# A change to a kernel

A Trainium2 kernel in raw Bass. Each change is traced through the code before it is run; then its result is given, and at the end why.

## The inputs

From the reference program:

~~~python
D_MODEL = 1024
BATCH = 1
SEQ = 1024
DEPTH = 1
DEC_BATCH = 1
DEC_SEQ = 512
PAST_LEN = 128
GRID_W = 64
N_Q_HEADS = 8
N_KV_HEADS = 2
HEAD_DIM = 64
GQA_GROUP = N_Q_HEADS // N_KV_HEADS
ROPE_HALF = HEAD_DIM // 2
ROPE_THETA = 10000.0
Q_BLOCK = 128
N_DN_HEADS = 4
DN_HEAD_DIM = 128
DN_CONV_K = 3
DN_CHUNK = 64
D_FF = 4 * D_MODEL
EPS = 1e-6
ATT_Q = N_Q_HEADS * HEAD_DIM
ATT_KV = N_KV_HEADS * HEAD_DIM
DN_W = N_DN_HEADS * DN_HEAD_DIM
PART_SIZES = [ATT_Q, ATT_KV, ATT_KV, 3 * DN_W, DN_W, 2 * N_DN_HEADS, 2 * N_DN_HEADS, 2 * D_MODEL]
PROJ_WIDTH = sum(PART_SIZES)
SPLIT_IDX = [int(v) for v in np.cumsum(PART_SIZES[:-1])]
kernel_name = "hybrid_gqa_gdn_bidir_encoder"
_drawn_inputs = setup_inputs
def setup_inputs(seed: int = 0) -> dict:
    key = jax.random.key(seed)
    ks = jax.random.split(key, 20)
    f32 = jnp.float32
    def nrm(k, shape, fan_in):
        return jax.random.normal(k, shape, f32) * fan_in ** -0.5
    def gain(k, shape):
        return 1.0 + 0.05 * jax.random.normal(k, shape, f32)
    dt = jnp.exp(jax.random.uniform(ks[8], (DEPTH, 2, N_DN_HEADS), f32,
                                    minval=math.log(1e-3), maxval=math.log(1e-1)))
    return {
        "x_prompt": jax.random.normal(ks[0], (BATCH, SEQ, D_MODEL), f32),
        "x_sample": jax.random.normal(ks[1], (DEC_BATCH, DEC_SEQ, D_MODEL), f32),
        "ln1_pre_g": gain(ks[2], (DEPTH, D_MODEL)),
        "w_in": nrm(ks[3], (DEPTH, D_MODEL, PROJ_WIDTH), D_MODEL),
        "attn_q_norm_g": gain(ks[4], (DEPTH, HEAD_DIM)),
        "attn_k_norm_g": gain(ks[5], (DEPTH, HEAD_DIM)),
        "dn_conv_w": nrm(ks[6], (DEPTH, DN_CONV_K, 3 * DN_W), DN_CONV_K),
        "dn_A_log": jnp.log(jax.random.uniform(ks[7], (DEPTH, 2, N_DN_HEADS), f32, minval=1.0, maxval=16.0)),
        "dn_dt_bias": dt + jnp.log(-jnp.expm1(-dt)),
        "dn_out_norm_g": gain(ks[9], (DEPTH, DN_HEAD_DIM)),
        "w_attn_branch": nrm(ks[10], (DEPTH, ATT_Q, D_MODEL), ATT_Q),
        "w_dn_branch": nrm(ks[11], (DEPTH, DN_W, D_MODEL), DN_W),
        "w_out": nrm(ks[12], (DEPTH, D_MODEL, D_MODEL), D_MODEL),
        "ln1_post_g": gain(ks[13], (DEPTH, D_MODEL)),
        "ln2_pre_g": gain(ks[14], (DEPTH, D_MODEL)),
        "w_ff_in": nrm(ks[15], (DEPTH, D_MODEL, D_FF), D_MODEL),
        "w_ff_out": nrm(ks[16], (DEPTH, D_FF, D_MODEL), D_FF),
        "ln2_post_g": gain(ks[17], (DEPTH, D_MODEL)),
    }
def setup_inputs(seed=0):
    import zlib
    import numpy as np
    out = dict(_drawn_inputs(seed))
    spreads = {}
    factors = {'attn_q_norm_g': 8.0, 'attn_k_norm_g': 8.0}
    for name, (base, spread) in spreads.items():
        noise = np.random.default_rng([zlib.crc32(name.encode()), seed]).standard_normal(out[name].shape)
        drawn = base * np.exp(spread * noise) if base else spread * noise
        out[name] = __import__('jax').numpy.asarray(drawn.astype(out[name].dtype))
    for name, factor in factors.items():
        out[name] = (out[name] * factor).astype(out[name].dtype)
    return out
~~~

## The kernel

This version passes the check below. Parts that the changes do not touch are left out, as marked.

~~~python
from contextlib import ExitStack
import concourse.bass as bass
from concourse import mybir
import numpy as np
F32 = mybir.dt.float32
F32R = mybir.dt.float32r
ACT = mybir.ActivationFunctionType
ALU = mybir.AluOpType
AX = mybir.AxisListType
P = 128
D = 1024
KD = D // P
T0, T1 = 1024, 512
TOK = T0 + T1
NT = TOK // P
SEQS = [(0, T0 // P), (T0 // P, T1 // P)]
NG = TOK // 512
GRID_W = 64
NQH, NKVH, HD = 8, 2, 64
NH, DH = 4, 128
NBA = 4 * NH
# ... lines 22 to 32 left out
def along(ap, axis, n):
    a = ap.unsqueeze(axis)
    shape = list(a.shape)
    shape[axis] = n
    return a.to_broadcast(shape)
# ... lines 38 to 40 left out
class Core:
    def __init__(self, nc, ctx, phase):
        self.nc, self.ctx, self.phase = nc, ctx, phase
        self.sems = []
    def sb(self, name, shape, dt=F32):
        return self.ctx.enter_context(self.nc.sbuf_tensor(name, shape, dt))
    def ps(self, name, shape):
        return self.ctx.enter_context(self.nc.psum_tensor(name, shape, F32))
    def sem(self, name):
        s = self.nc.alloc_semaphore(f"{self.phase}_{name}")
        self.sems.append(s)
        return s
    def sems2(self, name):
        return [self.sem(f"{name}{u}") for u in range(2)]
def end_phase(nc, *cores):
    nc.clear_and_free_semaphores([sem for core in cores for sem in core.sems])
# ... lines 57 to 66 stand in the diff
            sp.dma_start(self.feat[:, u, a:b], io[src].rearrange("(n p) t -> p n t", p=P)[:, :, tok]).then_inc(self.arrived[u], 16)
        sp.dma_start(self.ba[:, u], io["ba_s"][:, tok]).then_inc(self.arrived[u], 16)
# ... lines 69 to 80 left out
def ahead(eng, n, stage1, stage2, early=None, peel=1):
# ... lines 82 to 88 left out
    with eng.Fori(0, n // 2 - peel) as i:
        for u in range(2):
# ... lines 91 to 97 stand in the diff
    Q = 7
# ... lines 99 to 112 left out
    COLS = {"plain": (0, "qkv_s"), "conv": (DQKV_COL, "dqkv_s"), "silu": (DZ_COL, "z_s"), "gate": (GATE_COL, "gate_s")}
    KINDS = ["gate", "gate", "conv", "plain", "conv", "gate", "conv", "gate", "conv", "gate", "conv", "gate", "conv",
             "silu", "silu", "gate", "gate", "plain", "plain"]
    NJ = len(KINDS)
    STEPS = HALVES * NJ
    PAIRS = [(kind, KINDS[:n].count(kind)) for n, kind in enumerate(KINDS)] * HALVES
    CHANGE_HI = {(NJ - 1, 0): (0,), (NJ - 1, 1): (1,), (NJ - 1, 2): (2,), (NJ - 1, 3): (3,), (NJ - 1, 4): (4,), (NJ, 0): (5, 6)}
    CHANGE_LO = {(NJ - 1, 0): (0,), (NJ - 1, 1): (1,), (NJ, 0): (2, 3), (NJ, 1): (4,), (NJ, 2): (5,), (NJ, 4): (6,)}
    with ExitStack() as ctx:
# ... lines 122 to 132 left out
        part = c.sb("proj_part", [P, NB])
        xt = c.sb("x_tok", [P, 4, D])
        taps = c.sb("conv_taps", [P, 3 * NH, 3])
# ... lines 136 to 142 stand in the diff
        acc = c.ps("proj_ps", [P, 2, 4, 512])
# ... lines 144 to 146 left out
        xn_late, turned = xt[:, 2], xt[:, 3]
        junk, gain = spare(xraw[:, T1S]), spare(xraw[:, T2S])
# ... lines 149 to 177 left out
        with nc.Block("project") as block:
            @block.sync
            def _(sp):
# ... lines 181 to 226 left out
                for j in range(STEPS):
# ... lines 228 to 242 left out
                    if j == NJ + 7:
                        sp.wait_ge(s["x_lo"], 2 * Q)
                        sp.wait_ge(s["ba_stored"], 16)
                        for u in range(2):
# ... lines 247 to 252 stand in the diff
                    if j:
# ... lines 254 to 256 left out
            def _(pool):
                pool.memset(mhalf[:], -0.5).then_inc(s["mhalf_done"], 1)
                pool.wait_ge(s["mhalf_done"], 1)
                for t in range(NT):
                    pool.wait_ge(s["squared"], t + 1)
                    pool.tensor_scalar(stat[:, t, 1:2], stat[:, t, 0:1], 1.0 / D, EPS, ALU.mult, ALU.add).then_inc(s["ms_done"], 1)
                    pool.wait_ge(s["ms_done"], t + 1)
                    pool.tensor_tensor(stat[:, t, 2:3], stat[:, t, 1:2], mhalf[:], ALU.pow).then_inc(s["rstd_done"], 1)
                    if t >= HT:
                        pool.wait_ge(s["xn_done"], HT)
                        if t > HT:
                            pool.wait_ge(s["xt_done"], 2 * t)
                        pool.wait_ge(s["rstd_done"], t + 1)
                        pool.tensor_scalar(xn_late, xt[:, t % 2], stat[:, t, 2:3], None, ALU.mult).then_inc(s["xn_late"], 1)
# ... lines 271 to 618 left out
    def all_stored(eng):
        for u in range(2):
# ... lines 621 to 637 stand in the diff
        rot_a = c.sb("rot_a", [P, B, NQK, HD])
        rot_b = c.sb("rot_b", [P, NQK, HD])
# ... lines 640 to 645 left out
# ... lines 646 to 653 stand in the diff
# ... lines 654 to 657 left out
# ... lines 658 to 664 stand in the diff
# ... lines 665 to 705 left out
        def v_part(t, half):
            return v_all[:, :, bass.ds(t, 1), half * HD:(half + 1) * HD].rearrange("p n a d -> p n (a d)")
# ... lines 708 to 721 stand in the diff
                def store(u, t):
                    row = bass.ds(t, 1)
                    sp.wait_ge(s["back_copied"], t * 5 + 4)
                    sp.dma_start(io["dn_s"][row].rearrange("a p n -> p (a n)"),
                                 pack[:, u].rearrange("p a n -> p (a n)")).then_inc(stored[u], 16)
                projected(sp)
                with sp.Fori(0, NT // B - 1) as i:
                    for u in range(B):
                        load(u, i * B + (u + B), i * B + (u + B + 1))
                        store(u, i * B + u)
                for t in range(NT - B, NT):
                    store(t % B, t)
# ... lines 734 to 741 stand in the diff
                    pe.wait_ge(s["v_lo_done"], t + 1)
                    for k in range(6):
                        pe.transpose(ps[:, k // 4, (k % 4) * P:(k % 4 + 1) * P], feat[:, u, k], ident[:])
                    pe.matmul(ps[:, 1, 256:256 + NBA], feat_ba[:, u], fold[:], start=True, stop=True).then_inc(s["qkv_turned"], 1)
                def turn_dn(u, t, n):
                    pe.wait_ge(s["dn_copied"], t + 1)
# ... lines 748 to 771 left out
            def _(act):
# ... lines 773 to 800 left out
                def finish_heads(u, t):
# ... lines 802 to 804 left out
# ... lines 805 to 810 stand in the diff
# ... lines 811 to 817 left out
            @block.vector
# ... lines 819 to 824 stand in the diff
                    dve.tensor_tensor(v_part(t, 1), ps[:, 1, P:2 * P].rearrange("p (n d) -> p n d", d=HD),
                                      f32(v_part(t, 0)), ALU.subtract).then_inc(s["v_lo_done"], 1)
                    dve.wait_ge(s["qk_squared"], t + 1)
# ... lines 828 to 876 left out
                for t in range(NT - B, NT):
                    step(t % B, t, t // B)
            @block.gpsimd
# ... lines 880 to 897 stand in the diff
                    pool.tensor_tensor(rstd[:, u, 1], rstd[:, u, 0], mhalf[:], ALU.pow).then_inc(s["qk_rms"], 1)
                    pool.wait_ge(s["dn_mean"], t + 1)
                    pool.tensor_tensor(dn_rs[:, u, 1], dn_rs[:, u, 0], mhalf[:, 0:2 * NH], ALU.pow).then_inc(s["dn_rs_done"], 1)
# ... lines 901 to 918 left out
                pool.tensor_scalar(alog[:, 1], alog[:, 1], -1.0, None, ALU.mult).then_inc(s["x_done"], 1)
                pool.wait_ge(s["x_done"], 4)
                pool.tensor_tensor(gates[:, G], gates[:, R], along(alog[:, 1], 1, NT), ALU.mult).then_inc(s["x_done"], 1)
    def all_stored(eng):
        for u in range(B):
# ... lines 924 to 930 stand in the diff
# ... lines 931 to 937 left out
    with ExitStack() as ctx:
# ... lines 939 to 946 left out
# ... lines 947 to 957 stand in the diff
# ... lines 958 to 977 left out
            for f in outs:
# ... lines 979 to 991 stand in the diff
                    head = 2 * (it + x // TILES) + u
                    pe.wait_ge(s["expd"], it * TILES + (x + 1))
# ... lines 994 to 1029 left out
            def _(act):
                act.sem_inc(s["expd"], 2)
                def score(it, x):
                    n, j = x // 4, x % 4
                    nk = group[n % NGR][3]
                    act.wait_ge(s["maxed"], it * TILES + (x + 1))
                    act.activation(probs[:, n % 2, j, 0:nk * P], score_ps[:, j % 2, 0:nk // 4].rearrange("p b t -> p (b t)"), ACT.Exp,
                                   bias=neg_max[:, n % 2, j:j + 1], accum_out=row_sum[:, n % NGR, j:j + 1]).then_inc(s["expd"], 1)
                def keys(it, m):
                    act.wait_ge(s["turned"], it * KEYS + (m + 1))
                    act.wait_ge(s["pv_done"], it * KEYS + (m + 1))
                    act.activation(turned_hi[:, m % 4], turn_ps[:, m % 2], ACT.Copy).then_inc(s["hi_done"], 1)
                def copy_out(it, n):
                    act.wait_ge(s["pv_done"], it * KEYS + (first_key[n + 1] + 4))
                    act.activation(o_feat[:, n % 2], out_ps[:, n % 2], ACT.Copy).then_inc(s["o_copied"], 1)
                    if n == 1 and it:
                        store(it - 1)
                def store(it):
                    pair = slice(it * 2, it * 2 + 2)
                    act.wait_ge(s["o_added"], it * NGR + (NGR + 2))
                    act.dma_start(io["at_s"].rearrange("p (t h d) -> p t h d", h=NQH, d=HD)[:, :, pair], attn[:, :, pair]).then_inc(s["stored"], 16)
                schedule(act, score, keys, copy_out, None, None)
                store(TURNS - 1)
                act.wait_ge(s["stored"], 16 * TURNS)
                prepared(act)
            @block.vector
            def _(dve):
                dve.sem_inc(s["lo_done"], 2)
                dve.sem_inc(s["o_scaled"], 2)
                def score(it, x):
                    n, j = x // 4, x % 4
                    dve.wait_ge(s["scored"], it * TILES + (x + 1))
                    dve.tensor_reduce(neg_max[:, n % 2, j:j + 1], score_ps[:, j % 2, 0:group[n % NGR][3] // 4].rearrange("p b t -> p (b t)"),
                                      AX.X, ALU.max, negate=True).then_inc(s["maxed"], 1)
                def keys(it, m):
                    dve.wait_ge(s["hi_done"], it * KEYS + (m + 1))
                    dve.tensor_tensor(turned_lo[:, m % 4], turn_ps[:, m % 2], f32(turned_hi[:, m % 4]), ALU.subtract).then_inc(s["lo_done"], 1)
                def scale_out(it, n):
                    dve.wait_ge(s["expd"], it * TILES + (4 * n + 6))
                    dve.reciprocal(inv_sum[:, n % 2], row_sum[:, n % NGR]).then_inc(s["inverted"], 1)
                    dve.wait_ge(s["inverted"], it * NGR + (n + 1))
                    dve.wait_ge(s["o_turned"], it * NGR + (n + 1))
                    dve.wait_ge(s["o_added"], it * NGR + (n + 1))
                    dve.tensor_tensor(o_tok[:, n % 2], out_ps[:, n % 2].rearrange("p (j d) -> p j d", j=4),
                                      along(inv_sum[:, n % 2], 2, P), ALU.mult).then_inc(s["o_scaled"], 1)
                schedule(dve, score, keys, None, None, scale_out, lead=1)
            @block.gpsimd
            def _(pool):
                pool.sem_inc(s["o_added"], 2)
                for it in range(TURNS):
                    for n in range(NGR):
                        u, q0, k0, nk = group[n]
                        pool.wait_ge(s["o_scaled"], it * NGR + (n + 3))
                        pool.tensor_tensor(attn[:, q0:q0 + 4, it * 2 + u, :],
# ... lines 1084 to 1090 stand in the diff
    W = LV[0]
# ... lines 1092 to 1101 left out
    B = 2
    SLOTS = 8
    with ExitStack() as ctx:
# ... lines 1105 to 1117 left out
        x_m = c.sb("x_m", [P, 2, NH, HALF])
# ... lines 1119 to 1125 stand in the diff
        u_cut = c.sb("u_cut", [P, 2, B, NH, W])
# ... lines 1127 to 1141 left out
        const_in, ones_done, tables_done, split_done, u_in = (c.sem(n) for n in ("const_in", "ones_done", "tables_done", "split_done", "u_in"))
# ... lines 1143 to 1162 left out
        def steps(stages, before=None):
# ... lines 1164 to 1178 left out
        with nc.Block("deltanet") as block:
            @block.sync
            def _(sp):
# ... lines 1182 to 1212 left out
                for d in range(2):
                    for u in range(2):
# ... lines 1215 to 1221 stand in the diff
                        mm = pe.matmul(dst[:, h * width:(h + 1) * width], lhs(h), rhs(h), start=True, stop=True)
# ... lines 1223 to 1333 left out
                def new_out(d, g):
                    pe.wait_ge(s["qk_done"][d], g + 1)
                    pe.wait_ge(s["t_init"][d], min(g + 2, NT))
                    heads(ps[:, d, BA], lambda h: qk_d[:, d, g % FRONT, h], lambda h: v_new[:, d, h]).then_inc(s["o_mm"][d], 1)
                steps([(key_state, 0), (query_state, 0), (turn_r, 1), (solve, 0), (grow_x(0), 1), (new_state, 0), (grow_t(0), 1), (new_out, 0),
                       (gates, FRONT), (grow_x(1), 1), (key_products, FRONT), (grow_t(1), 1), (query_products, FRONT), (grow_x(2), 1), (grow_t(2), 1)])
# ... lines 1340 to 1347 stand in the diff
                def exp_decay(d, g):
# ... lines 1349 to 1404 left out
                    op.then_inc(s["k_dec_done"][d], 1)
# ... lines 1406 to 1412 stand in the diff
                    dve.tensor_copy(exact[:, 2 + d], masks[:, d, FAR])
                dve.tensor_copy(exact[:, 4], ident[:])
# ... lines 1415 to 1518 left out
                steps([(cut_gates, FRONT + 1)] + stages + [(decay_kk, FRONT)])
# ... lines 1520 to 1526 stand in the diff
                        if g == (base if q else -FRONT - 1):
                            for d in range(2):
                                if q:
                                    pool.wait_ge(s["state_ready"][d], base + q)
# ... lines 1531 to 1551 left out
                def spread_r(d, g):
# ... lines 1553 to 1556 left out
                    pool.tensor_tensor(r[:, d, g % 2].rearrange("p h (n w) -> p h n w", w=W), along(inv[:, d, k % 2, g - BATCHES[k][0]], 2, P // W),
# ... lines 1558 to 1564 stand in the diff
    LIVE = 7
    ORDER = [(f, ATTN) for f in range(LIVE)] + [(0, DN)] + [(f, ATTN) for f in range(LIVE, FT)] + [(f, DN) for f in range(1, FT)]
    GROUP = NT // NG
    with ExitStack() as ctx:
# ... lines 1569 to 1571 left out
        part = c.sb("branch_out", [P, LIVE, TOK])
# ... lines 1573 to 1575 left out
        sig = c.sb("gate_sig", [P, 2, TOK])
        dirs = c.sb("dn_dirs", [P, 2, 2, DNW])
# ... lines 1578 to 1584 stand in the diff
        turn_ps = c.ps("branch_turn", [P, 2, 512])
        acc = c.ps("branch_ps", [P, 2, NG, 512])
        at = part[:, LIVE - 4:LIVE].rearrange("p f t -> p (f t)")
# ... lines 1588 to 1594 stand in the diff
            return {0: (), 1: (0, 1, 2, 3)}.get(n, (2 * n, 2 * n + 1) if 2 * n < NT else ())
        with nc.Block("merge") as block:
            @block.sync
            def _(sp):
# ... lines 1599 to 1637 left out
            def _(pool):
                pool.memset(mhalf[:], -0.5).then_inc(s["mhalf_done"], 1)
                pool.wait_ge(s["mhalf_done"], 1)
                def root(t):
                    pool.wait_ge(s["squared"], t + 1)
                    pool.tensor_scalar(stat[:, t % 4, 1], stat[:, t % 4, 0], 1.0 / DH, EPS, ALU.mult, ALU.add).then_inc(s["ms_done"], 1)
                    pool.wait_ge(s["ms_done"], t + 1)
                    pool.tensor_tensor(stat[:, t % 4, 2], stat[:, t % 4, 1], mhalf[:], ALU.pow).then_inc(s["rstd_done"], 1)
                def split(n):
                    pool.wait_ge(w_in[n % 2], 16 * (n // 2 + 1))
                    if n >= 2:
                        pool.wait_ge(s["acc_done"], n - 1)
                    pool.tensor_copy(whi[:, n % 2], raw[:, n % 2]).then_inc(s["w_hi"], 1)
                    pool.wait_ge(s["w_hi"], n + 1)
                    pool.tensor_tensor(wlo[:, n % 2], raw[:, n % 2], f32(whi[:, n % 2]), ALU.subtract).then_inc(s["w_lo"], 1)
                split(0)
                split(1)
                for n in range(1, len(ORDER)):
                    if n + 1 < len(ORDER):
                        split(n + 1)
                    for t in tiles_of(n):
# ... lines 1659 to 1665 stand in the diff
                    for k in range(KB):
                        tr = pe.transpose(turn_ps[:, t % 2, k * P:(k + 1) * P], at[:, t * DNW + k * P:t * DNW + (k + 1) * P], ident[:])
                    tr.then_inc(s["at_turned"], 1)
                def turn_dn(t):
                    pe.wait_ge(s["normed"], t + 1)
# ... lines 1671 to 1696 left out
                for n in range(2, len(ORDER)):
# ... lines 1698 to 1701 left out
# ... lines 1702 to 1708 stand in the diff
                    act.activation(x_hi[:, ATTN, :, t * P:(t + 1) * P], turn_ps[:, t % 2].rearrange("p (k t) -> p k t", k=KB), ACT.Copy).then_inc(s["at_hi"], 1)
                def squares(t):
                    act.wait_ge(s["summed"], t + 1)
                    if t >= 4:
                        act.wait_ge(s["normed"], t - 3)
# ... lines 1714 to 1751 left out
            def _(dve):
# ... lines 1753 to 1761 left out
                    dve.tensor_tensor(osum[:, t % 4].rearrange("p h d -> p (h d)"), dirs[:, t % 2, 0], dirs[:, t % 2, 1], ALU.add).then_inc(s["summed"], 1)
# ... lines 1763 to 1795 left out
                for n in range(2, len(ORDER)):
                    turned = tiles_of(n - 1)
# ... lines 1798 to 1801 left out
                    if turned:
                        dn_low(turned[-1])
                    for t in tiles_of(n):
# ... lines 1805 to 1811 stand in the diff
    wlo = [at(f"wo_lo{k}", kb, [P, D], F32R) for k, kb in enumerate((48, 52, 56, 64, 68, 76, 80, 144))]
# ... lines 1813 to 1819 left out
# ... lines 1820 to 1826 stand in the diff
    names = ("const_in", "mhalf_done", "passed", "w_hi", "w_lo", "m_hi", "m_lo", "products", "post_sq", "post_ms", "post_rstd",
             "post_normed", "h_done", "pre_sq", "pre_ms", "pre_rstd", "pre_normed", "turned", "copied")
# ... lines 1829 to 1836 left out
# ... lines 1837 to 1843 stand in the diff
# ... lines 1844 to 1885 left out
    def turn(pe, u, t):
        pe.wait_ge(s["pre_normed"], t + 1)
        pe.wait_ge(s["copied"], t + 1)
        for k in range(KD):
# ... lines 1890 to 1896 stand in the diff
# ... lines 1897 to 1979 left out
    def vector(dve):
        dve.sem_inc(s["h_done"], 2)
        dve.sem_inc(s["post_normed"], 2)
# ... lines 1983 to 1989 stand in the diff
            dve.scalar_tensor_tensor(halves(h[:, u]), product_banks(u), stat[:, u, 0, 2:3], halves(gains[0][:]),
                                     ALU.mult, ALU.mult).then_inc(s["post_normed"], 1)
# ... lines 1992 to 2024 left out
def ff_in(nc, io, c, follow, seam, acc):
    NJ = DFF // 256
    HALVES = 2
    NB = TOK // (2 * HALVES)
# ... lines 2029 to 2053 left out
    part = c.sb("ff_part", [P, NB])
# ... lines 2055 to 2075 left out
        for n0, n1, after in ((1, NJ // 2 - 2, range(NJ - 4, NJ + 2)), (NJ // 2 + 1, NJ - 1, range(2 * NJ - 2, 2 * NJ))):
# ... lines 2077 to 2085 left out
    def known(j, value):
        return isinstance(j, int) and j == value
# ... lines 2088 to 2246 left out
    def early_sums(dve, n):
# ... lines 2248 to 2254 left out
        else:
# ... lines 2256 to 2263 stand in the diff
            dve.tensor_tensor(stage[:, u, HS3], stage[:, u, H11], stage[:, u, H21], ALU.subtract).then_inc(s["h_sum"], 1)
            dve.wait_ge(s["h_sum"], j * 4 + 1)
            dve.tensor_tensor(stage[:, u, HS2], stage[:, u, HS1], stage[:, u, H11], ALU.subtract).then_inc(s["h_sum"], 1)
# ... lines 2267 to 2273 stand in the diff
            if more and not late:
                weight_sums(dve, 1 - u, j + 1)
            for q in range(Q):
# ... lines 2277 to 2295 left out
                if q == 5:
                    dve.wait_ge(s["product"], count(j, 5))
                    base = both if known(j, 0) else part
                    dve.tensor_tensor(stage[:, u, H12], tiles(base[:]), tiles(late_bank(u, j, BANK_C)), ALU.add).then_inc(s["c21_done"], 1)
                if q == 6:
                    dve.wait_ge(s["product"], count(j, 6))
                    if known(j, 0):
# ... lines 2303 to 2308 stand in the diff
                    weight_sums(dve, 1 - u, j + 1)
# ... lines 2310 to 2330 left out
def ff_out(nc, io, c, follow, first, base):
    KP = DFF // (2 * P)
    NM = NT // 2
    HC = D // 2
# ... lines 2335 to 2342 left out
    KPART = KP // PARTS
# ... lines 2344 to 2353 left out
    def at(name, kb, shape, dt=F32):
        return nc.alloc_sbuf_tensor_at(name, shape, dt, offset=base + int(kb * 1024))
# ... lines 2356 to 2362 left out
    part = [at(f"w2_part{r}", kb, [P, KPART, HC]) for r, kb in enumerate((172, 188))]
    gain = at("gain_g", 196, [P, D])
    stat = at("stat_g", 206, [P, NTILES, 3])
    mhalf = at("mhalf_g", 206.5, [P, 1])
    acc = first["acc"].rearrange("p u b n -> p (u b) n")
# ... lines 2368 to 2616 left out
            dve.scalar_tensor_tensor(y[m][:, i], y[m][:, i], stat[:, idx, 2:3], gain[:], ALU.mult, ALU.mult).then_inc(s["normed"], 1)
# ... lines 2618 to 2644 left out
    def gpsimd(pool):
        pool.memset(mhalf[:], -0.5).then_inc(s["mhalf_done"], 1)
        pool.wait_ge(s["mhalf_done"], 1)
        for idx in range(NTILES):
            pool.wait_ge(s["squared"], idx + 1)
            pool.tensor_scalar(stat[:, idx, 1:2], stat[:, idx, 0:1], 1.0 / D, EPS, ALU.mult, ALU.add).then_inc(s["ms_done"], 1)
            pool.wait_ge(s["ms_done"], idx + 1)
# ... lines 2652 to 2664 stand in the diff
            @block.sync
            def _(sp):
                m["sync"](sp)
                a["sync"](sp)
                b["sync"](sp)
            @block.tensor
            def _(pe):
                m["tensor"](pe)
                a["tensor"](pe)
                b["tensor"](pe)
            @block.scalar
            def _(act):
                m["scalar"](act)
                a["scalar"](act)
                b["scalar"](act)
            @block.vector
            def _(dve):
                m["vector"](dve)
                a["vector"](dve)
                b["vector"](dve)
            @block.gpsimd
            def _(pool):
                m["gpsimd"](pool)
                b["gpsimd"](pool)
        c_mix.sems += c_in.sems + c_out.sems
    end_phase(nc, c_mix)
SCRATCH = {"qkv_s": (QKV_W, TOK), "dqkv_s": (3 * DNW, TOK), "z_s": (DNW, TOK), "ba_s": (2 * NBA, TOK),
# ... lines 2692 to 2706 stand in the diff
    angles = [np.floor(tok / GRID_W)[:, None] * inv, (tok % GRID_W)[:, None] * inv]
    cos = np.concatenate([np.cos(a) for a in angles for _ in range(2)], 1)
# ... lines 2709 to 2711 left out
    block = a // 16 == b // 16
# ... lines 2713 to 2727 left out
    io = {k: nc.dram_tensor(f"in_{k}", v.shape, F32, kind="ExternalInput").ap() for k, v in arrays.items()}
    for k, shape in SCRATCH.items():
        io[k] = nc.dram_tensor(f"s_{k}", shape, F32, kind="Internal").ap()
# ... lines 2731 to 2734 left out
~~~

## The check

Each version is built for the chip and then run in the instruction-level simulator with its race detector on. The run must end, and the outputs must be finite and agree with the reference within bounds. A version can fail by a data race, a semaphore race, a deadlock, NaN or inf, wrong values, a read of memory that it has not written, or a refusal by the build. The simulator fills memory that was never written with NaN and refuses most reads of bytes that still belong to an earlier tile.

## Change 1, to the kernel above

~~~diff
--- before.py
+++ after.py
@@ -57,10 +57,21 @@
     nc.all_engine_barrier()
 class Tiles:
     RING = 3
+    SPACE = 35 * 1024 + 64
     def __init__(self, nc, base):
         self.feat = nc.alloc_sbuf_tensor_at("feat", [P, self.RING, 18, P], F32, offset=base + 84 * 1024)
         self.ba = nc.alloc_sbuf_tensor_at("feat_ba", [2 * NBA, self.RING, P], F32, offset=base + 111 * 1024)
+        self.rope = nc.alloc_sbuf_tensor_at("rope", [P, NT, 2, HD], F32, offset=base + 112 * 1024 + 512)
+        self.gain = nc.alloc_sbuf_tensor_at("qk_gain", [P, 2, HD], F32, offset=base + 118 * 1024 + 512)
+        self.fold = nc.alloc_sbuf_tensor_at("fold_ba", [2 * NBA, NBA], F32, offset=base + 119 * 1024)
         self.arrived = [nc.alloc_semaphore(f"tile_in{u}") for u in range(self.RING)]
+        self.consts = nc.alloc_semaphore("tile_consts")
+    def load_consts(self, sp, io):
+        sp.dma_start(self.rope[:], io["rope"].rearrange("(t p) (a d) -> p t a d", p=P, a=2)).then_inc(self.consts, 16)
+        for kind, src in enumerate(("attn_q_norm_g", "attn_k_norm_g")):
+            sp.dma_start(self.gain[:, kind], io[src][0].partition_broadcast(P)).then_inc(self.consts, 16)
+        for part in range(2):
+            sp.dma_start(self.fold[part * NBA:(part + 1) * NBA], io["ident"][0:NBA, 0:NBA]).then_inc(self.consts, 16)
     def load(self, sp, io, u, t):
         tok = bass.ds(t * P, P)
         for a, b, src in ((0, 6, "qkv_s"), (6, 18, "dqkv_s")):
@@ -91,7 +102,7 @@
             step(u, i * 2 + u)
     for t in range(n - 2 * peel, n):
         step(t % 2, t)
-def project(nc, io, next_tiles):
+def project(nc, io, ident, next_tiles):
     HALVES = 2
     NB = TOK // (2 * HALVES)
     KH = KD // 2
@@ -136,7 +147,6 @@
         edge = c.sb("conv_edge", [P, 3 * NH, 2])
         ba_raw = c.sb("ba_raw", [P, KD, 2 * NBA])
         ba_w = c.sb("ba_w", [P, KD, 2 * NBA], F32R)
-        ident = c.sb("ident_a", [P, P])
         gain_t = c.sb("ln1_gain", [P, KD])
         stat = c.sb("x_stat", [P, NT, 3])
         mhalf = c.sb("mhalf_a", [P, 1])
@@ -247,6 +257,7 @@
                             sp.wait_ge(stored[u], 32 * ((NJ + 1 - u) // 2))
                         for t in range(next_tiles.RING):
                             next_tiles.load(sp, io, t, t)
+                        next_tiles.load_consts(sp, io)
                     if j % NJ == 3:
                         sp.wait_ge(s["ba_copied"], 2 * (j // NJ) + 2)
                         sp.dma_start(io["ba_s"][:, 2 * NB * (j // NJ):2 * NB * (j // NJ + 1)], conv[0:2 * NBA, 0:2 * NB]).then_inc(s["ba_stored"], 16)
@@ -621,17 +632,16 @@
             eng.wait_ge(stored[u], 32 * (STEPS // 2))
         eng.wait_ge(s["ba_stored"], 16 * HALVES)
     return c, all_stored
-def prepare(nc, io, heads, tiles, projected):
+def prepare(nc, io, heads, ident, tiles, projected):
     B = 3
     NQK = NQH + NKVH
     QK = NQK * HD
     with ExitStack() as ctx:
         c = Core(nc, ctx, "prepare")
-        c.sb("feat_space", [P, B * 19 * P])
+        c.sb("feat_space", [P, Tiles.SPACE // 4])
         feat, feat_ba, tile_in = tiles.feat, tiles.ba, tiles.arrived
-        c.sems += tile_in
-        fold = c.sb("fold_ba", [2 * NBA, NBA])
-        rope = c.sb("rope", [P, NT, 2, HD])
+        c.sems += tile_in + [tiles.consts]
+        fold, rope, gain = tiles.fold, tiles.rope, tiles.gain
         table = c.sb("rope_gained", [P, 2, NT, 2, HD])
         qk = c.sb("qk_tok", [P, B, NQK, HD])
         qk_sq = c.sb("qk_sq", [P, NQK, HD])
@@ -646,8 +656,6 @@
         pack = c.sb("dn_pack", [P, B, 4, DNW])
         qt, kt, v_all = heads["q"], heads["k"], heads["v"]
         ba = c.sb("ba_tok", [P, NT, 4 * NH])
-        gain = c.sb("qk_gain", [P, 2, HD])
-        ident = c.sb("ident_b", [P, P])
         mhalf = c.sb("mhalf_b", [P, NQK])
         gates = c.sb("dn_gates", [P, 6, NT, 2 * NH])
         alog = c.sb("alog_row", [P, 2, 2 * NH])
@@ -658,7 +666,7 @@
         BACK = (6, 7, 5, 6, 7)
         HEADS = ((0, NQH), (NQH, NQK))
         stored = [c.sem(f"p_stored{u}") for u in range(B)]
-        names = ("const_in", "fold_in", "rope_in", "const_done", "qkv_turned", "dn_turned", "qkv_copied", "qk_squared", "dn_copied",
+        names = ("const_in", "const_done", "qkv_turned", "dn_turned", "qkv_copied", "qk_squared", "dn_copied",
                  "v_lo_done", "qk_summed", "dn_summed", "qk_rms", "dn_rs_done", "qk_scaled", "dn_scaled",
                  "rot_b_done", "rot_step", "split_done", "back_turned", "back_copied", "gate_step", "x_done", "bg_stored", "dn_squared", "qk_mean", "dn_mean")
         s = {n: c.sem(n) for n in names}
@@ -708,14 +716,8 @@
         with nc.Block("prepare") as block:
             @block.sync
             def _(sp):
-                for dst, src in ((gain[:, 0], "attn_q_norm_g"), (gain[:, 1], "attn_k_norm_g")):
-                    sp.dma_start(dst, io[src][0].partition_broadcast(P)).then_inc(s["const_in"], 16)
-                sp.dma_start(ident[:], io["ident"]).then_inc(s["const_in"], 16)
-                for part in range(2):
-                    sp.dma_start(fold[part * NBA:(part + 1) * NBA], io["ident"][0:NBA, 0:NBA]).then_inc(s["fold_in"], 16)
                 sp.dma_start(alog[:, 0], io["dn_A_log"].rearrange("a b -> (a b)").partition_broadcast(P)).then_inc(s["const_in"], 16)
                 sp.dma_start(dtb[:], io["dn_dt_bias"].rearrange("a b -> (a b)").partition_broadcast(P)).then_inc(s["const_in"], 16)
-                sp.dma_start(rope[:], io["rope"].rearrange("(t p) (a d) -> p t a d", p=P, a=2)).then_inc(s["rope_in"], 16)
                 def load(u, t, turned):
                     sp.wait_ge(s["dn_turned"], turned)
                     tiles.load(sp, io, u, t)
@@ -734,8 +736,7 @@
             @block.tensor
             def _(pe):
                 pe.sem_inc(s["dn_turned"], B)
-                pe.wait_ge(s["const_in"], 80)
-                pe.wait_ge(s["fold_in"], 32)
+                pe.wait_ge(tiles.consts, 80)
                 def turn_qkv(u, t, n):
                     pe.wait_ge(tile_in[u], n * 48 + 48)
                     pe.wait_ge(s["qkv_copied"], t + 1)
@@ -805,6 +806,7 @@
                     back(4, t, kt[:, :, tok])
                 staggered(act, turn_qkv, finish_heads, turn_dn, finish_dn)
                 BETA, G, X, E, L, R = range(6)
+                act.wait_ge(s["const_in"], 32)
                 act.activation(gates[:, BETA], ba[:, :, 0:2 * NH], ACT.Sigmoid).then_inc(s["gate_step"], 1)
                 act.activation(alog[:, 1], alog[:, 0], ACT.Exp).then_inc(s["gate_step"], 1)
                 act.wait_ge(s["x_done"], 1)
@@ -819,6 +821,17 @@
             def _(dve):
                 for n in ("v_lo_done", "dn_scaled", "qk_summed", "dn_summed"):
                     dve.sem_inc(s[n], 1)
+                dve.wait_ge(tiles.consts, 80)
+                dve.tensor_scalar(gain[:, 0], gain[:, 0], HD ** -0.5, None, ALU.mult).then_inc(s["const_done"], 1)
+                dve.wait_ge(s["const_done"], 1)
+                for kind in range(2):
+                    dve.tensor_tensor(table[:, kind, :, 0], rope[:, :, 0], along(gain[:, kind], 1, NT), ALU.mult)
+                    swapped = gain[:, kind].rearrange("p (h r j) -> p h r j", h=2, r=2)
+                    for h in range(2):
+                        for r in range(2):
+                            at = slice(h * 32 + r * 16, h * 32 + r * 16 + 16)
+                            op = dve.tensor_tensor(table[:, kind, :, 1, at], rope[:, :, 1, at], along(swapped[:, h, 1 - r], 1, NT), ALU.mult)
+                op.then_inc(s["const_done"], 1)
                 dve.wait_ge(s["const_done"], 2)
                 def turn(u, t, n):
                     dve.wait_ge(s["qkv_copied"], t + 2)
@@ -880,18 +893,7 @@
             def _(pool):
                 pool.memset(mhalf[:], -0.5)
                 pool.memset(one[:], 1.0)
-                pool.wait_ge(s["const_in"], 80)
-                pool.wait_ge(s["rope_in"], 16)
-                pool.tensor_scalar(gain[:, 0], gain[:, 0], HD ** -0.5, None, ALU.mult).then_inc(s["const_done"], 1)
-                pool.wait_ge(s["const_done"], 1)
-                for kind in range(2):
-                    pool.tensor_tensor(table[:, kind, :, 0], rope[:, :, 0], along(gain[:, kind], 1, NT), ALU.mult)
-                    swapped = gain[:, kind].rearrange("p (h r j) -> p h r j", h=2, r=2)
-                    for h in range(2):
-                        for r in range(2):
-                            at = slice(h * 32 + r * 16, h * 32 + r * 16 + 16)
-                            op = pool.tensor_tensor(table[:, kind, :, 1, at], rope[:, :, 1, at], along(swapped[:, h, 1 - r], 1, NT), ALU.mult)
-                op.then_inc(s["const_done"], 1)
+                pool.wait_ge(s["const_in"], 32)
                 pool.wait_ge(s["const_done"], 2)
                 def turn(u, t, n):
                     pool.wait_ge(s["qk_mean"], t + 1)
@@ -924,7 +926,7 @@
             eng.wait_ge(stored[u], 16 * (NT // B + 1))
         eng.wait_ge(s["bg_stored"], 16)
     return c, all_stored
-def attend(nc, io, heads, prepared, cores):
+def attend(nc, io, heads, ident, prepared, cores):
     GROUPS = [(0, 0, T0 // P), (4, 0, T0 // P), (T0 // P, T0 // P, T1 // P)]
     NGR = 2 * len(GROUPS)
     group = [(u, *g) for u in range(2) for g in GROUPS]
@@ -947,11 +949,10 @@
         o_feat = c.sb("o_feat", [P, 2, 512])
         o_tok = c.sb("o_tok", [P, 2, 4, P])
         attn = c.sb("attn_tok", [P, NT, NQH, HD])
-        ident = c.sb("ident_c", [P, P])
         score_ps = c.ps("score_ps", [P, 2, 2, 512])
         turn_ps = c.ps("turn_ps", [P, 2, 512])
         out_ps = c.ps("out_ps", [P, 2, 512])
-        names = ("ident_in", "scored", "maxed", "expd", "turned", "hi_done", "lo_done", "pv_done", "o_copied", "o_turned",
+        names = ("scored", "maxed", "expd", "turned", "hi_done", "lo_done", "pv_done", "o_copied", "o_turned",
                  "inverted", "o_scaled", "o_added", "stored")
         s = {n: c.sem(n) for n in names}
         def schedule(eng, score, keys, copy_out, turn_out, scale_out, lead=0, flush=None):
@@ -979,13 +980,9 @@
                 if f:
                     f(TURNS - 1, NGR - 1)
         with nc.Block("attend") as block:
-            @block.sync
-            def _(sp):
-                sp.dma_start(ident[:], io["ident"]).then_inc(s["ident_in"], 16)
             @block.tensor
             def _(pe):
                 pe.sem_inc(s["pv_done"], 4)
-                pe.wait_ge(s["ident_in"], 16)
                 def score(it, x):
                     j = x % 4
                     u, q0, k0, nk = group[x // 4 % NGR]
@@ -1084,7 +1081,7 @@
                                            o_tok[:, n % 2, :, 0:HD], o_tok[:, n % 2, :, HD:P], ALU.add).then_inc(s["o_added"], 1)
     end_phase(nc, c, *cores)
 FWD, BWD = range(2)
-def deltanet(nc, io):
+def deltanet(nc, io, ident):
     NM = 6
     INCL, STRICT, FAR, BLOCK = range(4)
     LV = [16, 32, 64]
@@ -1119,7 +1116,6 @@
         x_last = c.sb("x_last", [P, 2, NH, HALF])
         masks = c.sb("masks", [P, 2, NM, P])
         exact = c.sb("exact_masks", [P, 5, P], F32R)
-        ident = c.sb("ident_d", [P, P])
         ones = c.sb("ones_d", [P, P])
         small = c.sb("block_masks", [P, 3, W])
         u_raw = c.sb("u_raw", [P, B, 2, NH, W])
@@ -1215,7 +1211,7 @@
                         sp.wait_ge(out_stored[d][u], 16 * (NT // 2))
             @block.tensor
             def _(pe):
-                pe.wait_ge(const_in, 64)
+                pe.wait_ge(const_in, 48)
                 pe.wait_ge(ones_done, 1)
                 def heads(dst, lhs, rhs, width=P):
                     for h in range(NH):
@@ -1340,8 +1336,7 @@
             @block.scalar
             def _(act):
                 act.dma_start(masks[:].rearrange("p a m j -> p (a m j)"), io["masks"]).then_inc(const_in, 16)
-                act.dma_start(ident[:], io["ident"]).then_inc(const_in, 16)
-                act.wait_ge(const_in, 64)
+                act.wait_ge(const_in, 48)
                 for d in range(2):
                     act.wait_ge(s["sums_mm"][d], 1)
                     act.activation(exps[:, d].rearrange("p a t h -> p (a t h)"), ps[:, d, BD, 0:3 * NT * NH], ACT.Exp).then_inc(s["sums_exp"][d], 1)
@@ -1406,7 +1401,7 @@
                 steps([(scale_q_state, 0), (first_t, 1), (copy_v_new, 0), (exp_decay, FRONT), (copy_turned(1), 1), (save(KK, "kk_mm", "kk_saved", "low_done"), FRONT), (save(QK, "qk_mm", "qk_saved", "qk_done"), FRONT), (copy_turned(2), 1), (copy_last, 1), (cut_gates, FRONT + 1), (decay_keys, 1)])
             @block.vector
             def _(dve):
-                dve.wait_ge(const_in, 64)
+                dve.wait_ge(const_in, 48)
                 dve.tensor_copy(g_hi[:], bg[:, G]).then_inc(split_done, 1)
                 for d in range(2):
                     dve.tensor_copy(exact[:, d], masks[:, d, STRICT])
@@ -1520,7 +1515,7 @@
             @block.gpsimd
             def _(pool):
                 pool.memset(ones[:], 1.0).then_inc(ones_done, 1)
-                pool.wait_ge(const_in, 64)
+                pool.wait_ge(const_in, 48)
                 pool.wait_ge(split_done, 2)
                 def clear_state(g):
                     for q, (base, n) in enumerate(SEQS):
@@ -1558,7 +1553,7 @@
                                        along(masks[:, d, BLOCK].rearrange("p (n w) -> p n w", w=W), 1, NH), ALU.mult).then_inc(s["r_spread"][d], 1)
                 steps([(tables, FRONT), (decay_qk, FRONT), (spread_r, 2), (set_inverse, FRONT)], clear_state)
     return c
-def merge(nc, io, core):
+def merge(nc, io, ident, core):
     KB = NQH * HD // P
     FT = KD
     ATTN, DN = range(2)
@@ -1578,7 +1573,6 @@
         osum = c.sb("dn_sum", [P, 4, NH, DH])
         z = c.sb("z_feat", [P, 4, NH, P])
         gated = c.sb("dn_gated", [P, 2, NH, P])
-        ident = c.sb("ident_e", [P, P])
         stat = c.sb("dn_stat", [P, 4, 3, NH])
         gain = c.sb("dn_gain", [P, 1])
         mhalf = c.sb("mhalf_e", [P, NH])
@@ -1588,7 +1582,7 @@
         dirs_in, w_in, sig_in = (c.sems2(n) for n in ("dirs_in", "w_in", "sig_in"))
         z_in = [c.sem(f"z_in{n}") for n in range(4)]
         at_in = [c.sem(f"at_in{g}") for g in range(NG)]
-        names = ("ident_in", "gain_in", "mhalf_done", "summed", "squared", "ms_done", "rstd_done", "normed", "at_turned", "at_hi", "at_lo",
+        names = ("gain_in", "mhalf_done", "summed", "squared", "ms_done", "rstd_done", "normed", "at_turned", "at_hi", "at_lo",
                  "dn_turned", "dn_gated", "dn_hi", "dn_lo", "w_hi", "w_lo", "acc_done", "evacuated", "scaled", "stored")
         s = {n: c.sem(n) for n in names}
         def tiles_of(n):
@@ -1659,7 +1653,6 @@
                         root(t)
             @block.tensor
             def _(pe):
-                pe.wait_ge(s["ident_in"], 16)
                 def turn_at(t):
                     if t >= 2:
                         pe.wait_ge(s["at_lo"], t - 1)
@@ -1702,7 +1695,6 @@
                     products(n, list(range(NG)), tiles_of(n - 1))
             @block.scalar
             def _(act):
-                act.dma_start(ident[:], io["ident"]).then_inc(s["ident_in"], 16)
                 act.dma_start(gain[:], io["dn_out_norm_g"].rearrange("a d -> d a")).then_inc(s["gain_in"], 16)
                 def at_high(t):
                     act.wait_ge(s["at_turned"], t + 1)
@@ -1805,7 +1797,7 @@
                         sum_directions(t)
                     evacuate(n)
     end_phase(nc, c, core)
-def mix_out(nc, io, c, seam, acc, base):
+def mix_out(nc, io, c, seam, acc, base, ident):
     def at(name, kb, shape, dt=F32):
         return nc.alloc_sbuf_tensor_at(name, shape, dt, offset=base + int(kb * 1024))
     whi = [at(f"wo_hi{k}", kb, [P, D], F32R) for k, kb in enumerate((6, 10, 14, 22, 26, 34, 38, 130))]
@@ -1820,7 +1812,6 @@
     ht = at("h_turned", 188, [P, KD, P])
     junk = at("squares_f", 30, [P, D])
     gains = [at("gain_post", 18, [P, D]), at("gain_pre", 192, [P, D])]
-    ident = at("ident_f", 204, [P, P])
     stat = at("stat_f", 204.5, [P, 2, 2, 3])
     mhalf = at("mhalf_f", 204.625, [P, 1])
     m_in, x_in, stored, raw_in = c.sems2("m_in"), c.sems2("x_in"), c.sems2("stored"), [c.sem(f"raw_in{k}") for k in range(KD)]
@@ -1837,7 +1828,6 @@
     def sync(sp):
         sp.dma_start(gains[0][:], io["ln1_post_g"][0].partition_broadcast(P)).then_inc(s["const_in"], 16)
         sp.dma_start(gains[1][:], io["ln2_pre_g"][0].partition_broadcast(P)).then_inc(s["const_in"], 16)
-        sp.dma_start(ident[:], io["ident"]).then_inc(s["const_in"], 16)
         def load_merged(u, t):
             sp.wait_ge(s["m_lo"], t + 1)
             sp.dma_start(mt[:, u].rearrange("p k t -> p (k t)"), io["m_s"][bass.ds(t, 1)].rearrange("a p k t -> p (a k t)")).then_inc(m_in[u], 16)
@@ -1890,7 +1880,7 @@
             tr = pe.transpose(turn_banks(u)[:, k // 4, (k % 4) * P:(k % 4 + 1) * P], hn[:, u, k * P:(k + 1) * P], ident[:])
         tr.then_inc(s["turned"], 1)
     def tensor(pe):
-        pe.wait_ge(s["const_in"], 48)
+        pe.wait_ge(s["const_in"], 32)
         def products(u, t):
             pe.wait_ge(s["m_lo"], t + 3)
             pe.wait_ge(s["post_normed"], t + 1)
@@ -1983,7 +1973,7 @@
         for k in range(KD):
             dve.wait_ge(s["w_hi"], k + 1)
             dve.tensor_tensor(wlo[k][:], raw[:, k], f32(whi[k][:]), ALU.subtract).then_inc(s["w_lo"], 1)
-        dve.wait_ge(s["const_in"], 48)
+        dve.wait_ge(s["const_in"], 32)
         def normed(u, t, pair):
             dve.wait_ge(s["post_rstd"], t + 1)
             dve.wait_ge(stored[u], pair * 32 + 32)
@@ -2256,8 +2246,6 @@
             fourth(dve, 0)
     def vector(dve):
         def hidden_sums(u, j):
-            if known(j, 0):
-                seam["all_stored"](dve)
             dve.wait_ge(s["row1_done"], j + 1)
             dve.wait_ge(s["row0_done"], j + 1)
             dve.tensor_tensor(stage[:, u, HS1], stage[:, u, H21], stage[:, u, H22], ALU.add).then_inc(s["h_sum"], 1)
@@ -2267,7 +2255,7 @@
             dve.wait_ge(s["h_sum"], j * 4 + 3)
             dve.tensor_tensor(stage[:, u, HS4], stage[:, u, H12], stage[:, u, HS2], ALU.subtract).then_inc(s["h_sum"], 1)
         def mixed_at(q):
-            return q == 1
+            return q == 3
         def step(u, j, half):
             late = known(j, NJ)
             more = not isinstance(j, int) or j + 1 < 2 * NJ
@@ -2303,6 +2291,8 @@
                         dve.wait_ge(s["p1_p6_p5"], 1)
                     base = mixed if known(j, 0) else part
                     dve.tensor_tensor(stage[:, u, H21], tiles(base[:]), tiles(late_bank(u, j, BANK_D)), ALU.add).then_inc(s["c12_done"], 1)
+                if known(j, 1) and q == 1:
+                    seam["all_stored"](dve)
                 if mixed_at(q) and not known(j, 0):
                     hidden_sums(1 - u, j - 1)
                 if late and q == 5:
@@ -2652,13 +2642,13 @@
             pool.tensor_tensor(stat[:, idx, 2:3], stat[:, idx, 1:2], mhalf[:], ALU.pow).then_inc(s["rstd_done"], 1)
     follow |= {"prefetch": prefetch, "next_hidden": next_hidden, "further_hidden": further_hidden, "opening_hi": opening_hi, "opening_lo": opening_lo}
     return {"sync": sync, "tensor": tensor, "scalar": scalar, "vector": vector, "gpsimd": gpsimd}
-def mix_and_feed_forward(nc, io):
+def mix_and_feed_forward(nc, io, ident):
     with ExitStack() as ctx:
         c_mix, c_in, c_out = Core(nc, ctx, "mix"), Core(nc, ctx, "ff_in"), Core(nc, ctx, "ff_out")
         base = -(-nc.sbuf_base // 32) * 32
         follow, seam = {}, {}
         acc = c_in.ps("ff_ps", [P, 2, 4, 512])
-        m = mix_out(nc, io, c_mix, seam, acc, base)
+        m = mix_out(nc, io, c_mix, seam, acc, base, ident)
         a = ff_in(nc, io, c_in, follow, seam, acc)
         b = ff_out(nc, io, c_out, follow, a, base)
         with nc.Block("mix_and_feed_forward") as block:
@@ -2692,15 +2682,17 @@
            "gate_s": (2 * D, TOK), "dn_s": (NT, P, 4 * DNW), "bg_s": (P, 2 * NT * 2 * NH), "at_s": (P, NT * NQH * HD), "do_s": (2, NT, P, DNW),
            "m_s": (NT, P, KD, P), "h_s": (TOK, D), "ht_s": (KD, P, TOK), "hq_s": (2, 7, NT // 4, P, DFF // (2 * P), P)}
 def program(nc, io):
-    tiles = Tiles(nc, -(-nc.sbuf_base // 32) * 32)
-    core_a, projected = project(nc, io, tiles)
     with ExitStack() as ctx:
-        c = Core(nc, ctx, "heads")
-        heads = {"q": c.sb("q_heads", [P, NQH, TOK], F32R), "k": c.sb("k_heads", [P, 2 * NKVH, TOK], F32R), "v": c.sb("v_heads", [P, NKVH, NT, P], F32R)}
-        core_b, prepared = prepare(nc, io, heads, tiles, projected)
-        attend(nc, io, heads, prepared, (core_a, core_b))
-    merge(nc, io, deltanet(nc, io))
-    mix_and_feed_forward(nc, io)
+        ident = ctx.enter_context(nc.sbuf_tensor("ident", [P, P], F32))
+        tiles = Tiles(nc, -(-nc.sbuf_base // 32) * 32)
+        core_a, projected = project(nc, io, ident, tiles)
+        with ExitStack() as held:
+            c = Core(nc, held, "heads")
+            heads = {"q": c.sb("q_heads", [P, NQH, TOK], F32R), "k": c.sb("k_heads", [P, 2 * NKVH, TOK], F32R), "v": c.sb("v_heads", [P, NKVH, NT, P], F32R)}
+            core_b, prepared = prepare(nc, io, heads, ident, tiles, projected)
+            attend(nc, io, heads, ident, prepared, (core_a, core_b))
+        merge(nc, io, ident, deltanet(nc, io, ident))
+        mix_and_feed_forward(nc, io, ident)
 def constants():
     tok = np.concatenate([np.arange(T0), np.arange(T1)]).astype(np.float32)
     inv = (np.float32(10000.0) ** (-np.arange(0, 32, 2, dtype=np.float32) / np.float32(32))).astype(np.float32)
~~~

### Trace

1. Hunks in order:
   - `Tiles`: adds `rope`, `gain`, `fold`, `consts`, `load_consts` and `SPACE`.
   - `project`: takes `ident`, drops `ident_a`, calls `load_consts` at `j == NJ + 7`.
   - `prepare`: enlarges `feat_space`. Constants come from `Tiles`, and `fold_in`/`rope_in` go. `const_in` falls from 80 to 32, PE waits on `tiles.consts`, ACT gains a wait, and table building moves from Pool to DVE.
   - `attend`, `deltanet`, `merge`, `mix_out`: lose their own `ident` and its DMA. Counts fall 64 to 48 and 48 to 32, and `ident_in` goes.
   - `ff_in`: `seam["all_stored"]` leaves `hidden_sums` for `j == 1, q == 1`, and `mixed_at` moves from 1 to 3.
   - `program`: allocates the shared `ident` before everything else.

2. Fixed addresses, relative to base. `feat` takes 3*18*128*4 = 27648 B, so 84K to 111K. `feat_ba` takes 1536 B, to 112.5K. `rope` takes 12*2*64*4 = 6144 B, to 118.5K. `gain` takes 512 B, to 119K. `fold` takes 16*4 = 64 B, to 119K+64. `SPACE` is 35K+64, so it ends at 84K+35K+64 = 119K+64. These agree exactly.

3. Does the reservation in `prepare` cover that range? The heads take 8*1536*4 = 48K, 4*1536*4 = 24K and 2*12*128*4 = 12K, 84K in all. `feat_space` then starts at 84K and ends at 119K+64. The new `ident` is 512 B, a multiple of 32, and it is allocated before `Tiles` computes its base. Heads and tiles therefore shift together.

4. Total space in `prepare`. Before: 28.5K + 64 + 6K for the space, fold and rope, plus 512 for `gain` and 512 for `ident_b`, which is 35.5K+64. After: 35K+64 plus the 512 B shared `ident`, which is 35.5K+64. No growth. `project`, `attend`, `deltanet` and `merge` each lose one 512 B tensor and gain the shared one. In `ff_out`, `mhalf_g` at 206.5K ends at 211460 B, plus 512 gives 211972 B. The usable 208 KiB is 212992 B, leaving 1020 B less the initial base. The initial base is not printed. The `ff_in` sizes are also left out, so its total cannot be formed.

5. Is the region 112.5K to 119K+64 dead in `project` when `load_consts` writes it? The DMA stands behind `sp.wait_ge(s["x_lo"], 2 * Q)`, `ba_stored` and `stored`. The allocations at 122 to 132 are left out. If hi and lo are 7 products of 4*384*4 = 6K each, they fill 0 to 84K. The tiles then lie over raw and temporary 6K slots, and six such slots would reach 120K. The old tiles already overlay that area under the same wait. `CHANGE_LO` ends at `(NJ, 4): (6,)`, before NJ+7. `x_lo` at 14 means both halves' last low parts are formed, after every read of the raw slots and sums. The printed lines show no conflict; the exact slot edge is unseen.

6. `tiles.consts`: one rope DMA, two gains and two folds give 5*16 = 80. PE and DVE both wait for 80, the full total, so partial completions of several DMAs cannot meet the wait early. That is the hazard the Trainium skill's DMA page describes for shared semaphores. The semaphore joins `c.sems` of `prepare`, whose core goes to `attend`'s `end_phase`, so it is cleared once, after all waits.

7. `const_in` in `prepare`: only `alog` and `dtb` remain, 32. Pool waits 32. ACT waits 32 before `Exp` on `alog[:, 0]`. The new ACT wait covers those loads itself now that PE no longer does, and it is present.

8. Table on DVE. Gain scaling increments `const_done` to 1 and is waited for, since same-engine read-after-write needs a wait. Ten table operations follow, and the last increments to 2. The Trainium skill states that the VectorE queue is strict FIFO, so count 2 covers the earlier writes. DVE and Pool wait for 2. All operands are fp32 in SBUF and the broadcasts are inputs only. No other engine writes `gain` or `table`.

9. Can the table hit bytes of `project` still being stored? It starts at 119K+64 where it stood at 118.5K+64, a 512 B shift. The store buffers' addresses and what the block end orders are not printed. `projected(sp)` covers the DRAM side. This stays a small open risk.

10. `ident`: who writes it first? The `project` hunk removes only the allocation; the DMA into `ident[:]` sits in lines left out and now names the parameter. Later phases only read it. The `prepare` PE has no wait of its own for it and relies on project's PE having waited for it and on the block boundary. No later allocation covers it, since the outer context holds it.

11. Counts elsewhere. `deltanet` loses one of four DMAs, 64 to 48, and all four engines are changed alike. DVE's `exact[:, 4]` copy reads the shared `ident`. `mix_out` keeps two gain DMAs, 32, changed on PE and DVE. `merge` drops the sole printed `ident_in` wait along with the name. `attend` drops its only DMA on SP along with the PE wait.

12. `ff_in`: is `known(j, 1)` ever true? The loop tuples (1, 6) followed by `range(12, 18)`, with NJ = 16, fit loops over pairs: i = 1..5 gives j = 2..11. So j = 0 and 1 are peeled integers. The old seam wait was met at j = 1, q = 1, inside `hidden_sums(0, 0)`. The new one sits at the same point, before the q = 3 sums. The first H writes at j = 0 came before the wait in both versions.

13. Does q = 3 close a cycle? At step j, DVE consumes products 1 to 3 of j, then sums j-1. Sums of j-1 write slot 1-u while step j writes slot u. A store of slot u from j-2 needs sums made in step j-1, already behind DVE. Slot 1-u is next written in step j+1. At `j == NJ` the q = 3 branch still runs before `late and q == 5`. The printed lines show no product of step j that needs `h_sum` of j-1; the left-out PE and ACT lines are not judged.

14. Weighing. Every count and address in print agrees. The riskiest new access is the rope DMA over `project`'s 112.5K to 118.5K, guarded by `sp.wait_ge(s["x_lo"], 2 * Q)`. Residual risks are the 512 B shift of `table` against stores in flight, and the later hidden sums. The forecast is a pass.

Verdict before the run: it passes the check (chance of passing: 80 in 100).

### Result

The version failed with a data race.

~~~text
RaceCondition: Single-core race (core 0)
READ(mhalf_b) without proper synchronization with prior op WRITE(mhalf_b) which is Pool instruction #37, but this READ is only synchronized with Pool instructions through #36.
Prior Instruction I-8963 :  PL Memset out=[dt.float32@mhalf_b_set:[[10, 128], [1, 10]]] mode=Const constant=3204448256 
Current Instruction I-8968 :  PL TensorTensor wait:S[prepare_qk_mean]>=1 out=[dt.float32@qk_rstd_set+10:[[60, 128], [1, 10]]] in=[dt.float32@qk_rstd_set:[[60, 128], [1, 10]], dt.float32@mhalf_b_set:[[10, 128], [1, 10]]] op=AluOpType.pow  update:S[prepare_qk_rms]++1
  Fi
~~~

## Trying a fix

The message says that the Pool `pow` writing `qk_rstd` reads `mhalf_b`, written by Pool Memset #37, while it is synchronized with Pool only through #36; its text is cut after "Fi". Before the change Pool did the gain scaling and the table products itself. Their `const_done` increments came after both memsets in Pool order, so `pool.wait_ge(s["const_done"], 2)` also covered `mhalf` and `one`. The change moved those operations to DVE, so the same wait now proves DVE's work but not Pool's memsets. `const_in` counts DMAs, and the printed `prepare_qk_mean` wait closes nothing. A repair can supply a Pool increment after the memsets and a Pool wait for it. Adding it to `const_done` would let DVE's wait for 1 pass before the gain scaling, so a separate semaphore on the later memset serves.

~~~diff
--- before.py
+++ after.py
@@ -667,5 +667,5 @@
         HEADS = ((0, NQH), (NQH, NQK))
         stored = [c.sem(f"p_stored{u}") for u in range(B)]
-        names = ("const_in", "const_done", "qkv_turned", "dn_turned", "qkv_copied", "qk_squared", "dn_copied",
+        names = ("const_in", "const_done", "filled", "qkv_turned", "dn_turned", "qkv_copied", "qk_squared", "dn_copied",
                  "v_lo_done", "qk_summed", "dn_summed", "qk_rms", "dn_rs_done", "qk_scaled", "dn_scaled",
                  "rot_b_done", "rot_step", "split_done", "back_turned", "back_copied", "gate_step", "x_done", "bg_stored", "dn_squared", "qk_mean", "dn_mean")
@@ -893,5 +893,6 @@
             def _(pool):
                 pool.memset(mhalf[:], -0.5)
-                pool.memset(one[:], 1.0)
+                pool.memset(one[:], 1.0).then_inc(s["filled"], 1)
+                pool.wait_ge(s["filled"], 1)
                 pool.wait_ge(s["const_in"], 32)
                 pool.wait_ge(s["const_done"], 2)
~~~

`filled` reaches 1 when the memset of `one` completes, which follows the memset of `mhalf` in Pool order, so every later Pool read of either is covered. The wait cannot deadlock, because its increment stands directly before it, and no existing count or SBUF size changes. The change removed two semaphores here and added one in `Tiles`, so the total of `prepare` and `Tiles` returns to its old value. The run had reached `prepare`; faults in later phases, above all the moved hidden sums, may still show. A pass is likely. Chance of passing: 77 in 100.

The patched version passed the check.

The pass confirms that the increment on the `one` memset and Pool's wait for it close the race on `mhalf`; the patched version was not run on a chip. It cures the fault and adds no wait on another engine. It gives up only Pool running on before its two memsets complete. The printed lines show no other place to mend. The run also passed the moved hidden sums, which no run tested alone.

## Why change 1 failed

The rule comes from the message: a Pool read of what an earlier Pool instruction wrote needs the writer's completion observed, and program order alone does not supply it. Before the change, Pool's own wait for increments that it made after `pool.memset(mhalf[:], -0.5)` supplied that. An increment made by DVE covers Pool's earlier writes only where DVE has first waited, directly or through another engine, for a Pool increment made after them, and the printed DVE lines up to `const_done` 2 hold no such wait.

On a chip, both operands start at the same partition and span 128, so each Q7 core reads what it wrote itself. The Trainium skill's GPSIMD page places its hazard where a different core wrote the bytes. It does not promise write-to-read visibility within one core, so harm is unclear.

The trace in hindsight. Step 8 went wrong. It checked the moved block only where it arrived, on DVE, and noted "DVE and Pool wait for 2", without asking what that wait had given Pool when Pool itself made the increments. No step visited `pool.memset(mhalf[:], -0.5)`, printed in the same hunk just above the deleted block, with no `then_inc`. Other phases print the missing pattern: `pool.memset(mhalf[:], -0.5).then_inc(s["mhalf_done"], 1)` followed by a wait.

Step 8 also used VectorE's FIFO order to make count 2 cover the earlier table writes. That part held: the readers wait on the increment of the last table operation, and the patched version keeps that form.

Step 4's sum for `mhalf_g` holds. Step 14 called the rope DMA the riskiest new access; the patched version keeps that DMA and its guard unchanged. Steps 13 and 14 left the hidden-sum order as a risk; the patched version keeps it unchanged.

To carry over. When a block of instructions moves from one engine to another, list what its increments and waits also ordered on the old engine, and check every access left before it that nothing else signals, such as a memset, against the later instructions that relied on that order.
